# A change to a kernel

A Trainium2 kernel in Tile. Each change is traced through the code before it is run; then its result is given, and at the end why.

## The inputs

From the reference program:

~~~python
D_MODEL = 1024
BATCH = 1
SEQ = 512
DEPTH = 1
HEAD_DIM = 64
BLOCK = 128
EPS = 1e-6
NEG_INF = -1e30
SWA_Q_HEADS = 8
SWA_KV_HEADS = 2
SWA_WINDOW = 128
DIL_PATTERNS = ((128, 1), (512, 4), (2048, 16))
N_DIL = 3
DIL_HEADS = 4
SSM_GROUP = 16
SSM_GROUPS = 32
SSM_WIDTH = SSM_GROUP * SSM_GROUPS
SSM_STATE = 64
DT_MIN = 1e-3
DT_MAX = 1e-1
N_BRANCH = 3
FFN_DIM = 2816
CONV_WIDTH = 3
A_Q = SWA_Q_HEADS * HEAD_DIM
A_KV = SWA_KV_HEADS * HEAD_DIM
B_Q = N_DIL * DIL_HEADS * HEAD_DIM
B_KV = DIL_HEADS * HEAD_DIM
GATE_W = N_BRANCH * D_MODEL
IN_SPLITS = (A_Q, A_KV, A_KV, B_Q, B_KV, B_KV, SSM_WIDTH, GATE_W)
IN_WIDTH = A_Q + 2 * A_KV + B_Q + 2 * B_KV + SSM_WIDTH + GATE_W
kernel_name = "hybrid_swa_dilated_s5_gated_block"
~~~

The reference program's inputs, by name, type and shape:

~~~text
x: float32 [1, 512, 1024]
norm_mix: float32 [1, 1024]
w_in: float32 [1, 1024, 5632]
attn_sinks: float32 [1, 8]
ssm_lambda_re: float32 [1, 32, 64]
ssm_lambda_im: float32 [1, 32, 64]
ssm_log_dt: float32 [1, 32]
ssm_b_re: float32 [1, 32, 64, 16]
ssm_b_im: float32 [1, 32, 64, 16]
ssm_c_re: float32 [1, 32, 16, 64]
ssm_c_im: float32 [1, 32, 16, 64]
ssm_d: float32 [1, 512]
w_glu: float32 [1, 512, 512]
b_glu: float32 [1, 512]
w_branch_a: float32 [1, 512, 1024]
w_branch_b: float32 [1, 256, 1024]
w_branch_c: float32 [1, 512, 1024]
w_out: float32 [1, 1024, 1024]
norm_ffn: float32 [1, 1024]
w_up: float32 [1, 1024, 5632]
conv_w: float32 [1, 3, 5632]
conv_b: float32 [1, 5632]
w_down: float32 [1, 2816, 1024]
norm_final: float32 [1024]
~~~

## The kernel

This version passes the check below. Parts that the changes do not touch are left out, as marked.

~~~python
import math
from contextlib import ExitStack
import concourse.bass as bass
import concourse.tile as tile
from concourse import mybir
from concourse._compat import with_exitstack
from concourse.masks import make_identity
F32 = mybir.dt.float32
F32R = mybir.dt.float32r
I32 = mybir.dt.int32
AF = mybir.ActivationFunctionType
ALU = mybir.AluOpType
AX = mybir.AxisListType
T = 512
DM = 1024
KD = DM // 128
NT = T // 128
FF = 2816
NF = FF // 128
EPS = 1e-6
NEG = -1e30
SCALE = 0.125
C_QA, C_KA, C_VA, C_QD, C_KD, C_VD, C_U, C_G = 0, 512, 640, 768, 1536, 1792, 2048, 2560
@with_exitstack
def hybrid_block(
    ctx: ExitStack,
    tc: tile.TileContext,
    x, norm_mix, w_in, attn_sinks, lam_re, lam_im, log_dt, b_re, b_im, c_re, c_im, d_skip,
    w_glu, b_glu, w_branch_a, w_branch_b, w_branch_c, w_out, norm_ffn, w_up, conv_w, conv_b,
    w_down, norm_final, out,
):
    nc = tc.nc
    V, S, G, PE, SY = nc.vector, nc.scalar, nc.gpsimd, nc.tensor, nc.sync
    ctx.enter_context(tc.manual_schedule())
    const = ctx.enter_context(tc.tile_pool(name="const", bufs=1))
    st = ctx.enter_context(tc.tile_pool(name="st", bufs=4))
    hp_ = ctx.enter_context(tc.tile_pool(name="hT", bufs=1))
    yp = ctx.enter_context(tc.tile_pool(name="y8k", bufs=3))
    sl = ctx.enter_context(tc.tile_pool(name="sl", bufs=46))
    dr = ctx.enter_context(tc.tile_pool(name="dr", bufs=2, space=bass.MemoryType.DRAM))
    psp = ctx.enter_context(tc.tile_pool(name="psp", bufs=2, space=bass.MemoryType.PSUM))
    PSB = {"mm": 2, "sc": 2, "pt": 2, "o": 2}
    def slot(shape, dt=F32, name="s"):
        return sl.tile(shape, dt, tag="s", name=name)
    def y8(shape, dt=F32, name="y"):
        return yp.tile(shape, dt, tag="y8", name=name)
    def bank(tag, shape=(128, 512), name=None):
        return psp.tile(list(shape), F32, tag=tag, bufs=PSB[tag], name=name or tag)
    def cst(shape, name, dt=F32):
        return const.tile(shape, dt, name=name)
    def copy_act(o, i, scale=None):
        if scale is None:
            S.activation(o, i, AF.Copy)
        else:
            S.activation(o, i, AF.Copy, scale=scale)
    class Chunk:
        def __init__(self, loads, pieces):
            self.loads, self.defs, self.p = loads, pieces, {}
            self.own = pieces[0][2] is not None
        def load(self):
            self.raw = st.tile([128, 2048], F32, tag="raw", bufs=2, name="raw")
            for dst, src in self.loads:
                SY.dma_start(dst(self.raw), src)
        def split(self, i, hi_eng=None, lo_eng=None):
            shape, pairs, mk = self.defs[i]
            hi, lo = (mk or piece)(shape, "whi"), (mk or piece)(shape, "wlo")
            for view, src in pairs:
                r = src(self.raw)
                if hi_eng is None:
                    copy_act(view(hi), r)
                else:
                    hi_eng.tensor_copy(view(hi), r)
                (lo_eng or V).tensor_tensor(view(lo), r, view(hi).bitcast(F32), op=ALU.subtract)
            self.p[i] = (hi, lo)
    def piece(shape, tag):
        return st.tile(shape, F32R, tag=tag, name=tag)
    def full(t):
        return t
    def cols(w, c0):
        def v(r):
            return r[:, :].rearrange("p (k n) -> p k n", n=256)
        c = Chunk([(v, w.rearrange("(k p) n -> p k n", p=128)[:, :, c0:c0 + 256])],
                  [([128, 4, 256], [(lambda t: t[:, :, :], lambda r, i=i: v(r)[:, 4 * i:4 * i + 4, :])], None)
                   for i in range(2)])
        c.get = lambda k, a: tuple(t[:, k % 4, a * 128:a * 128 + 128] for t in c.p[k // 4])
        return c
    def qcols(w, cc):
        def v(r):
            return r[:, :].rearrange("p (k g n) -> p k g n", g=2, n=128)
        def src(r, i, j):
            return v(r)[:, 4 * i:4 * i + 4].rearrange("p k g (j d) -> p k j g d", j=2)[:, :, j, :, :]
        loads = []
        for g in range(2):
            c0 = C_QA + g * 256 + cc * 128
            loads.append((lambda r, g=g: v(r)[:, :, g, :],
                          w.rearrange("(k p) n -> p k n", p=128)[:, :, c0:c0 + 128]))
        c = Chunk(loads, [([128, 4, 2, 2, 64],
                           [(lambda t, j=j: t[:, :, j, :, :], lambda r, i=i, j=j: src(r, i, j)) for j in range(2)],
                           None) for i in range(2)])
        c.get = lambda k, a: tuple(t[:, k % 4, a, :, :].rearrange("p g d -> p (g d)") for t in c.p[k // 4])
        return c
    def rows(nk, n, loads):
        pc = 1024 // nk
        def v(r):
            return r[:, :].rearrange("p (k n) -> p k n", n=n)
        c = Chunk([(lambda r, d=d: d(v(r)), s) for d, s in loads],
                  [([128, nk, pc], [(lambda t: t[:, :, :], lambda r, i=i: v(r)[:, :, i * pc:(i + 1) * pc])], None)
                   for i in range(n // pc)])
        def get(k, a):
            o = a * 128 % pc
            return tuple(t[:, k, o:o + 128] for t in c.p[a * 128 // pc])
        c.get = get
        return c
    def krows(w, k0, nk, c0, mk=None):
        def v(r):
            return r[:, 0:nk * 512].rearrange("p (k n) -> p k n", n=512)
        c = Chunk([(v, w.rearrange("(k p) n -> p k n", p=128)[:, k0:k0 + nk, c0:c0 + 512])],
                  [([128, 2, 512], [(lambda t: t[:, :, :], lambda r, i=i: v(r)[:, 2 * i:2 * i + 2, :])], None)
                   for i in range(nk // 2)] if mk is None else
                  [([128, 1, 512], [(lambda t: t[:, :, :], lambda r, i=i: v(r)[:, i:i + 1, :])], mk)
                   for i in range(nk)])
        n = 2 if mk is None else 1
        c.get = lambda k: tuple(t[:, k % n, :] for t in c.p[k // n])
        return c
    def mm3(ps, w, xh, xl, first, last):
        wh, wl = w
        PE.matmul(ps, wh, xh, start=first, stop=False)
        PE.matmul(ps, wh, xl, start=False, stop=False)
        PE.matmul(ps, wl, xh, start=False, stop=last)
    def mm3m(ps, xh, xl, w, first, last):
        wh, wl = w
        PE.matmul(ps, xh, wh, start=first, stop=False)
        PE.matmul(ps, xh, wl, start=False, stop=False)
        PE.matmul(ps, xl, wh, start=False, stop=last)
    def tile_mm(ps, w, c, nk, act, o=slice(0, T)):
        for k in range(nk):
            xh, xl = act(k)
            mm3(ps[:, o], w.get(k, c), xh[:, o], xl[:, o], k == 0, k == nk - 1)
    units = []
    early = {}
    plan = {}
    def add(chunk, fn):
        units.append((chunk, fn))
        return len(units) - 1
    def before(u, *fns):
        plan.setdefault(u, []).extend(fns)
    def run(first, live):
        order, start, last = [], [], {}
        for u, (c, _) in enumerate(units):
            if id(c) not in last:
                order.append(c)
                start.append(u)
            last[id(c)] = u
        state = {"loaded": 1, "live": live}
        done = [0] * len(order)
        done[0] = len(first.defs)
        def load_to(n):
            while state["loaded"] < min(n, len(order)):
                order[state["loaded"]].load()
                state["loaded"] += 1
        def split_to(ci, n):
            if ci >= len(order):
                return
            c = order[ci]
            while done[ci] < min(n, len(c.defs)):
                if not c.own:
                    if state["live"] == 4:
                        return
                    state["live"] += 1
                c.split(done[ci], None, G if c.own and done[ci] % 2 else V)
                done[ci] += 1
            if done[ci] == len(c.defs):
                load_to(ci + 3)
        load_to(3)
        cur = -1
        for u, (c, fn) in enumerate(units):
            ci = order.index(c)
            cur = max(cur, ci)
            split_to(ci, 99)
            assert done[ci] == len(c.defs)
            if cur + 1 < len(order):
                left = len(order[cur + 1].defs) - done[cur + 1]
                split_to(cur + 1, done[cur + 1] - (-left // (start[cur + 1] - u)))
            for c2, n in early.get(u, []):
                split_to(order.index(c2), n)
            for f in plan.get(u, []):
                f()
            fn()
            if last[id(c)] == u and not c.own:
                state["live"] -= len(c.defs)
    queue = []
    deferring = [False]
    def emit(fn):
        if deferring[0]:
            queue.append(fn)
        else:
            fn()
    def pump(n):
        for _ in range(min(n, len(queue))):
            queue.pop(0)()
    def ts(o, i, s1, op0, s2=None, op1=None):
        if op1 is None:
            emit(lambda: V.tensor_scalar(o, i, s1, None, op0=op0))
        else:
            emit(lambda: V.tensor_scalar(o, i, s1, s2, op0=op0, op1=op1))
        return o
    def stt(o, a, s, b, op0, op1):
        emit(lambda: V.scalar_tensor_tensor(o, a, s, b, op0=op0, op1=op1))
        return o
    def tt(o, a, b, op, eng=None):
        emit(lambda: (eng or V).tensor_tensor(o, a, b, op=op))
        return o
    mhalf = cst([128, 1], "mhalf")
    V.memset(mhalf, -0.5)
    warm = cst([128, 1], "warm")
    S.activation(warm, mhalf, AF.Tanh)
    ident = cst([128, 128], "ident")
    make_identity(nc, ident)
    xa = [y8([128, 2, DM], name=f"x{i}") for i in range(2)]
    def load_x(t):
        SY.dma_start(xa[t // 2][:, t % 2, :], x[0, t * 128:(t + 1) * 128, :])
    load_x(0)
    load_x(1)
    vrow = cst([8, 128], "vrow")
    SY.dma_start(vrow, norm_mix.rearrange("o (k p) -> (o k) p", p=128))
    cu = [cols(w_in[0], C_U + c * 256) for c in range(2)]
    cu[0].load()
    prow = cst([48, 128], "prow")
    lrow = cst([48, 2], "lrow")
    SY.dma_start(prow[0:16, :], lam_re.rearrange("o (q g) p -> (o q) (g p)", g=2))
    SY.dma_start(prow[16:32, :], lam_im.rearrange("o (q g) p -> (o q) (g p)", g=2))
    SY.dma_start(lrow[32:48, :], log_dt.rearrange("o (q g) -> (o q) g", g=2))
    load_x(2)
    load_x(3)
    cu[1].load()
    vrow2 = cst([48, 128], "vrow2")
    drow = cst([48, 32], "drow")
    V.memset(vrow2, 0.0)
    SY.dma_start(vrow2[0:8, :], norm_ffn.rearrange("o (k p) -> (o k) p", p=128))
    SY.dma_start(vrow2[8:12, :], b_glu.rearrange("o (k p) -> (o k) p", p=128))
    SY.dma_start(drow[32:48, :], d_skip.rearrange("o (q c) -> (o q) c", c=32))
    braw = [slot([128, 16, 16], name="braw") for _ in range(2)]
    for tl, src in zip(braw, (b_re, b_im)):
        SY.dma_start(tl, src.rearrange("o (q g) p h -> (o g p) q h", g=2))
    craw = [slot([128, 4, 2, 64], name="craw") for _ in range(2)]
    for tl, src in zip(craw, (c_re, c_im)):
        for d in range(2):
            SY.dma_start(tl[:, :, d, :], src.rearrange("o (a b) h p -> (o b h) a p", b=8))
    sink = cst([128, 8], "sink")
    SY.dma_start(sink, attn_sinks.to_broadcast([128, 8]))
    hT = [hp_.tile([128, KD, T], F32R, tag=n, name=n) for n in ("hTh", "hTl")]
    stat = cst([128, 32], "stat")
    def rstd_of(dst, ss):
        V.tensor_scalar(dst, ss, 1.0 / DM, EPS, op0=ALU.mult, op1=ALU.add)
        G.tensor_tensor(dst, dst, mhalf.to_broadcast(list(dst.shape)), op=ALU.pow)
    def to_hT(pair, xs, gcol, dst, tags, hook=lambda: None):
        for kk in range(KD // 2):
            pb = bank(tags[kk % len(tags)], (128, 2, 256), name="nt")
            for a in range(2):
                for t in range(2):
                    k = 2 * kk + a
                    PE.transpose(pb[:, a, t * 128:(t + 1) * 128], xs[t](k), ident)
            o = slice(pair * 256, pair * 256 + 256)
            for k in (2 * kk, 2 * kk + 1):
                S.activation(dst[0][:, k, o], pb[:, k % 2, :], AF.Copy, scale=gcol[:, k:k + 1])
            for k in (2 * kk, 2 * kk + 1):
                V.scalar_tensor_tensor(dst[1][:, k, o], pb[:, k % 2, :], gcol[:, k:k + 1],
                                       dst[0][:, k, o].bitcast(F32), op0=ALU.mult, op1=ALU.subtract)
                hook()
    vcol = cst([128, 8], "vcol")
    vcol2 = cst([128, 48], "vcol2")
    bglu_h = cst([128, 4], "bglu_h")
    def square1(t):
        junk = st.tile([128, DM], F32, tag="whi", name="junk")
        S.activation(junk, xa[t // 2][:, t % 2, :], AF.Square, accum_out=stat[:, t:t + 1])
    def scale1(t):
        xv = xa[t // 2][:, t % 2, :]
        rstd_of(stat[:, 4 + t:5 + t], stat[:, t:t + 1])
        V.tensor_scalar(xv, xv, stat[:, 4 + t:5 + t], None, op0=ALU.mult)
    def trans1(pair, hook=lambda: None):
        to_hT(pair, [lambda k, i=i: xa[pair][:, i, k * 128:(k + 1) * 128] for i in range(2)], vcol[:, 0:8], hT,
              ("pt", "sc", "pt", "sc"), hook)
    def h_act(k):
        return hT[0][:, k, :], hT[1][:, k, :]
    P0_, P1_ = slice(0, 256), slice(256, 512)
    uT = [None]
    ups = {}
    def u_first(c):
        for a in range(2):
            ups[c, a] = bank("mm" if c == 0 else "o")
            for wl in range(2):
                for k in range(KD):
                    w, (xh, xl) = cu[c].get(k, a), h_act(k)
                    if wl:
                        PE.matmul(ups[c, a][:, P0_], w[1], xh[:, P0_], start=False, stop=k == KD - 1)
                    else:
                        PE.matmul(ups[c, a][:, P0_], w[0], xh[:, P0_], start=k == 0, stop=False)
                        PE.matmul(ups[c, a][:, P0_], w[0], xl[:, P0_], start=False, stop=False)
    def u_second(c):
        if c == 0:
            uT[0] = y8([128, 4, T], name="uT")
        for a in range(2):
            tile_mm(ups[c, a], cu[c], a, KD, h_act, P1_)
            copy_act(uT[0][:, 2 * c + a, :], ups[c, a])
    maskA = cst([128, 256], "maskA")
    maskB = cst([128, 256], "maskB")
# ... lines 307 to 310 left out
    def masks_pool():
        G.memset(maskA, 0.0)
        G.memset(maskB, 0.0)
        for m_, strict in ((maskA, 1), (maskB, 0)):
            G.affine_select(out=m_[:, 128:256], in_=m_[:, 128:256], pattern=[[-1, 128]], base=0,
                            channel_multiplier=1, compare_op=ALU.is_ge, fill=NEG)
            G.affine_select(out=m_[:, 0:128], in_=m_[:, 0:128], pattern=[[1, 128]], base=-strict,
                            channel_multiplier=-1, compare_op=ALU.is_ge, fill=NEG)
    def masks_dve():
        V.tensor_reduce(mod4, ident[:, :].rearrange("p (a b) -> p b a", b=4), axis=AX.X, op=ALU.add)
        V.tensor_scalar(mod4, mod4, -1.0, -NEG, op0=ALU.add, op1=ALU.mult)
        V.tensor_tensor(mask2[:, :].rearrange("p (a b) -> p a b", b=4),
                        maskB[:, 128:256].rearrange("p (a b) -> p a b", b=4),
                        mod4[:, None, :].to_broadcast([128, 32, 4]), op=ALU.min)
        V.tensor_scalar(nsink, sink, -1.0, None, op0=ALU.mult)
        V.tensor_reduce(i32, ident[:, :].rearrange("p (b c) -> p c b", c=32), axis=AX.X, op=ALU.add)
    cnt = [0]
    def tiny(n=16, dt=F32):
        cnt[0] += 1
        return cst([128, n], f"t{cnt[0]}", dt)[:, :]
    MUL, ADD, SUB = ALU.mult, ALU.add, ALU.subtract
    MAGIC = 12582912.0
    ex = [tiny() for _ in range(4)]
    exi = tiny(dt=I32)
    def exact_exp(o, i):
        c, k, r, p = ex
        ts(c, i, -87.0, ALU.max, 88.0, ALU.min)
        ts(k, c, 1.0 / math.log(2.0), MUL, MAGIC, ADD)
        ts(k, k, MAGIC, SUB)
        stt(r, k, -0.693359375, c, MUL, ADD)
        stt(r, k, 2.12194440e-4, r, MUL, ADD)
        ts(p, r, 1.0 / 5040.0, MUL)
        for f in (720.0, 120.0, 24.0, 6.0, 2.0, 1.0):
            stt(p, p, 1.0 / f, r, ADD, MUL)
        ts(exi, k, 127.0, ADD, 8388608.0, MUL)
        return stt(o, p, 1.0, exi.bitcast(F32), ADD, MUL)
    def exact_sincos(sn, cs, th):
        k, r, r2, s = ex
        ts(k, th, 2.0 / math.pi, MUL, MAGIC, ADD)
        ts(k, k, MAGIC, SUB)
        stt(r, k, -1.5703125, th, MUL, ADD)
        stt(r, k, -4.837512969970703125e-4, r, MUL, ADD)
# ... lines 353 to 364 left out
        ts(f, f, MAGIC, ADD)
        ts(f, f, MAGIC, SUB)
        q = stt(tiny(), f, -4.0, k, MUL, ADD)
        e1, e2, e3 = (ts(tiny(), q, float(v), ALU.is_equal) for v in (1, 2, 3))
# ... lines 369 to 380 left out
    def cmul(o, a, b, t, eng=None):
        tt(t[0], a[0], b[0], MUL, eng)
        tt(t[1], a[1], b[1], MUL, eng)
        tt(t[2], a[0], b[1], MUL, eng)
        tt(t[3], a[1], b[0], MUL, eng)
        tt(o[0], t[0], t[1], SUB, eng)
        tt(o[1], t[2], t[3], ADD, eng)
    pcol = cst([128, 48], "pcol")
# ... lines 389 to 391 left out
    def bc(v):
        return v[:, :, None].to_broadcast([128, 16, 16])
    def ssm_cols():
        V.tensor_copy(prow[32:48, :].rearrange("q (g p) -> q g p", g=2),
                      lrow[32:48, :, None].to_broadcast([16, 2, 64]))
        pp = bank("o")
        PE.transpose(pp[:, 0:48], prow, ident[0:48, 0:48])
        V.tensor_copy(pcol, pp[:, 0:48])
    def ssm_cols2():
        pp = bank("pt")
        PE.transpose(pp[:, 0:48], vrow2, ident[0:48, 0:48])
        V.tensor_copy(vcol2, pp[:, 0:48])
        V.tensor_scalar(bglu_h, vcol2[:, 8:12], 0.5, None, op0=ALU.mult)
    def ssm_scalars():
# ... lines 406 to 421 left out
        tmp2 = tt(tiny(), nr, li, MUL)
        tt(fi, fi, tmp2, SUB)
        tt(fi, fi, den, MUL)
        tt(mag4, mag, mag, MUL)
        tt(mag4, mag4, mag4, MUL)
        deferring[0] = False
    def ssm_phase():
        ct = [tiny() for _ in range(4)]
        def csq(a):
            o = (tiny(), tiny())
            cmul(o, a, a, ct, G)
            return o
        pw = [csq(csq((cs, sn)))]
        for _ in range(6):
            pw.append(csq(pw[-1]))
        te, ta = slot([128, 2, 16, 16], name="eb"), slot([128, 2, 16, 8], name="ea")
        tc_ = slot([128, 4, 16, 8], name="esc")
# ... lines 439 to 449 left out
    def ssm_b():
        deferring[0] = True
        W.append(y8([128, 2, 4, 16, 16], name="W"))
        wt.extend(slot([128, 2, 16, 16], name="wt") for _ in range(2))
        cmul([W[0][:, i, 3] for i in range(2)], [b[:, :, :] for b in braw], [bc(fr), bc(fi)],
             [t[:, i] for t in wt for i in range(2)])
        for tau in (2, 1, 0):
            cmul([W[0][:, i, tau] for i in range(2)], [W[0][:, i, tau + 1] for i in range(2)], [bc(ar), bc(ai)],
                 [t[:, i] for t in wt for i in range(2)])
        deferring[0] = False
    def ssm_c():
        v0 = slot([128, 2, 16, 16], name="V0")
        for i in range(2):
# ... lines 463 to 466 left out
            for g in range(2):
                copy_act(v0[64 * g:64 * g + 64, i], pbv[64 * g:64 * g + 64, :, g, :])
        V0.extend(v0[:, i] for i in range(2))
        DI.append(slot([128, 16, 32], name="DI"))
        tt(DI[0], i32[:, None, :].to_broadcast([128, 16, 32]), dcol[:, :, None].to_broadcast([128, 16, 32]), MUL)
        for i in range(2):
            for g in range(2):
                p = slice(64 * g, 64 * g + 64)
                copy_act(V0b[i][p, :, g, :], V0[i][p], scale=None if i == 0 else -1.0)
    def ssm_cpow():
        Vw.append(y8([128, 2, 4, 16, 16], name="Vw"))
        vt = [slot([128, 2, 16, 16], name="vt") for _ in range(2)]
        prev = V0
        for k in range(4):
            nxt = [Vw[0][:, i, k] for i in range(2)]
            cmul(nxt, prev, [bc(ar), bc(ai)], [t[:, i] for t in vt for i in range(2)], G)
            prev = nxt
            if k in (2, 3):
                yield
    INJ, OB, TZ, US, BDs = {}, {}, {}, {}, []
    def expand(dst, src, j, scale=None):
        for g in range(2):
            p = slice(64 * g, 64 * g + 64)
            copy_act(dst[p, :, :, g, :], src[p].rearrange("p k (t j) h -> p t k j h", j=4)[:, :, :, j, :], scale=scale)
    def ssm_bd(j):
        for i in range(2):
            expand(BDs[j % 2][i], W[0][:, i], j)
        US[j] = slot([128, 4, 128], name="us")
        for tau in range(4):
            V.tensor_copy(US[j][32 * tau:32 * tau + 32],
                          uT[0][32 * j:32 * j + 32].rearrange("p t (c a) -> p t c a", a=4)[:, :, :, tau])
    def ssm_inj(j):
        bd = BDs[j % 2]
        INJ[j] = [slot([128, 4, 128], name="inj") for _ in range(2)]
        for i in range(2):
            pb = bank("pt")
            for t in range(4):
                PE.transpose(pb[:, t * 128:(t + 1) * 128],
                             bd[i][:, t].rearrange("p k g h -> p (k g h)"), ident)
            copy_act(INJ[j][i][:, :, :], pb[:, :].rearrange("p (t c) -> p t c", t=4))
        pk = bank("o", (128, 4, 32))
        for t in range(4):
# ... lines 509 to 512 left out
        for ti in range(4):
            for to in range(ti + 1, 4):
                b = 3 - (to - ti)
                copy_act(tz[32 * ti:32 * ti + 32, :, to, :], pk[32 * b:32 * b + 32, :, :])
        for ti in range(4):
            tt(tz[32 * ti:32 * ti + 32, :, ti, :], pk[96:128, :, :],
               DI[0][96:128].rearrange("p (t j) c -> p t j c", j=4)[:, :, j, :], ADD)
    def ssm_ob(j):
        for i in range(2):
            expand(OB[j][i], Vw[0][:, i], j, None if i == 0 else -1.0)
    yS = []
    Es, Xs, A4s = {}, {}, {}
    def ssm_e(j):
        def v(tab):
            return tab.rearrange("p (t j) b -> p t j b", j=4)[:, :, j, :]
        b = [v(t)[:, :, None, :].to_broadcast([128, 4, 8, 16]) for t in eb]
        a = [v(t)[:, :, :, None].to_broadcast([128, 4, 8, 16]) for t in ea]
        E = [slot([128, 4, 8, 16], name="E") for _ in range(2)]
        t0 = slot([128, 4, 8, 16], name="et")
        tt(E[0], b[0], a[0], MUL, G)
        tt(t0, b[1], a[1], MUL, G)
        tt(E[0], E[0], t0, SUB, G)
        tt(E[1], b[0], a[1], MUL, G)
        tt(t0, b[1], a[0], MUL, G)
# ... lines 537 to 541 left out
    def ssm_m1(j):
# ... lines 543 to 545 left out
        for i in range(2):
            pb = bank("sc", (128, 4, 128))
            for t in range(4):
                PE.matmul(pb[:, t, :], inj[i][:, t, :], US[j][:, t, :], start=True, stop=True)
            s.append(pb[:, :, :].rearrange("p t c -> p (t c)"))
        a, b, zr, zi = (slot([128, 512], name="z")[:, :] for _ in range(4))
        tt(zr, s[0], Er, MUL)
# ... lines 553 to 555 left out
        tt(zr, zr, a, ADD, G)
        tt(zi, zi, b, SUB, G)
        a4 = A4s.pop(j)[:, :, :].rearrange("p t c -> p (t c)")
        V.tensor_tensor_scan(a, a4, zr, 0.0, op0=MUL, op1=ADD)
        V.tensor_tensor_scan(b, a4, zi, 0.0, op0=MUL, op1=ADD)
        X = [slot([128, 4, 128], name="X") for _ in range(2)]
        x3 = slot([128, 512], name="xt")[:, :]
        def sh(v):
            return v.rearrange("p (t c) -> p t c", c=128)[:, :, 0:127]
# ... lines 565 to 567 left out
        tt(x3, b, Ei, MUL)
        tt(X[0][:, :, 1:128], sh(zr), sh(x3), SUB, G)
        tt(zi, a, Ei, MUL)
        tt(b, b, Er, MUL)
        tt(X[1][:, :, 1:128], sh(zi), sh(b), ADD, G)
        Xs[j] = X
    def ssm_m2(j):
        if not yS:
            yS.append(y8([128, 4, T], name="yS"))
        X, tz, us, ob = Xs.pop(j), TZ.pop(j), US.pop(j), OB.pop(j)
        py = bank("o", (128, 4, 128))
# ... lines 579 to 583 left out
        for tau in range(4):
# ... lines 585 to 587 left out
            else:
                copy_act(o, py[32 * tau:32 * tau + 32])
    def to_nat(src, name, strided=False):
        pb = bank("pt")
        v = src[:, :].rearrange("p (i r) -> p r i", r=4) if strided else src[:, :].rearrange("p (b i) -> p b i", b=4)
        for b in range(4):
            PE.transpose(pb[:, b * 128:(b + 1) * 128], v[:, b, :], ident)
        o = slot([128, 4, 128], name=name)
        copy_act(o, pb[:, :].rearrange("p (b c) -> p b c", b=4))
        return o
    proj = {}
    def proj_unit(chunk, a, key):
        def fn():
            ps = bank("mm")
            tile_mm(ps, chunk, a, KD, h_act)
            proj[key] = slot([128, T], name="pj")
            copy_act(proj[key], ps)
        return add(chunk, fn)
    ya = []
    VA = []
    def attn_a(i):
# ... lines 609 to 612 left out
        P = {}
# ... lines 614 to 639 left out
        yield
        if not ya:
            ya.extend(y8([128, 4, T], F32R, name=f"ya{n}") for n in range(2))
        po = bank("o")
        for kb in range(nk):
            pTs = []
            for g in range(2):
# ... lines 647 to 649 left out
                pT = slot([128, T], name="pTA")
                copy_act(pT, pb)
                pTs.append(pT)
            yield
            for g in range(2):
# ... lines 655 to 657 left out
        o = slice(i * 128, i * 128 + 128)
        copy_act(ya[0][:, :, o], pov)
        tt(ya[1][:, :, o], pov, ya[0][:, :, o].bitcast(F32), SUB)
        yield
    zh, zl, yc = {}, {}, []
    GC = math.sqrt(2.0 / math.pi)
    def gelu(t):
        y = yS[0][:, t, :]
        a = slot([128, T], name="ge")
        S.activation(a, y, AF.Square, scale=math.sqrt(0.044715))
        stt(a, a, 1.0, y, ADD, MUL)
        yield
        S.activation(a, a, AF.Tanh, scale=GC)
        stt(y, a, 1.0, y, ADD, MUL)
        yield
        zh[t], zl[t] = slot([128, T], F32R, name="zh"), slot([128, T], F32R, name="zl")
        copy_act(zh[t], y)
        tt(zl[t], y, zh[t][:, :].bitcast(F32), SUB)
        yield
    def glu_unit(chunk, t):
        def fn():
            if not yc:
                yc.extend(y8([128, 4, T], F32R, name=f"yc{i}") for i in range(2))
            ps = bank("mm")
            tile_mm(ps, chunk, t, 4, lambda k: (zh[k], zl[k]))
            a = slot([128, T], name="gl")
            S.activation(a, ps, AF.Tanh, bias=bglu_h[:, t:t + 1], scale=0.25)
            stt(a, a, 1.0, yS[0][:, t, :], ADD, MUL)
            copy_act(yc[0][:, t, :], a, scale=0.25)
            stt(yc[1][:, t, :], a, 0.25, yc[0][:, t, :].bitcast(F32), MUL, SUB)
        return add(chunk, fn)
    yb = {}
    VB = {}
    def r4(v):
        return v.rearrange("p (i r) -> p r i", r=4)
    def attn_b(hp):
# ... lines 694 to 725 left out
        d1 = dr.tile([T, 4], F32, tag="d1", name="d1")
        nlp = cst([128, 4, 2, 2], f"nlpB{hp}")
        SQ = G
# ... lines 729 to 762 left out
        ew = cst([128, 3, 8], f"ewB{hp}")
        tt(ew, mn[:, None, :].to_broadcast([128, 3, 8]), nf, SUB)
        S.activation(ew, ew, AF.Exp)
        tt(lf, lf, ew, MUL)
# ... lines 767 to 770 left out
        d2 = dr.tile([T, 2], F32, tag="d2", name="d2")
# ... lines 772 to 786 left out
        for e in range(2):
# ... lines 788 to 790 left out
            pT = slot([128, T], name="pTB")
            copy_act(pT, pb)
            pTs.append(pT)
        for i in range(4):
            for e in range(2):
# ... lines 796 to 803 left out
        for kb in range(2):
            pTs = []
            first = 1 if kb == 0 else 0
            for e in range(2):
# ... lines 808 to 811 left out
                pT = slot([128, T], name="pTB")
                copy_act(pT[:, first * 128:], pb[:, first * 128:])
                pTs.append(pT)
            yield
            for i in range(first, 4):
# ... lines 817 to 819 left out
                              VB[hp][0][:, vb, 64 * e:64 * e + 64], pTs[e][:, i * 128:(i + 1) * 128],
                              start=False, stop=(kb == 1 and i == 3), skip_group_check=True)
        yb[hp] = [slot([128, T], F32R, name="yb") for _ in range(2)]
        copy_act(yb[hp][0], po)
        tt(yb[hp][1], po, yb[hp][0][:, :].bitcast(F32), SUB)
        yield
    m, th = {}, {}
    def gate_unit(chunk, a, b, d):
        def fn():
            ps = bank("mm")
            tile_mm(ps, chunk, a, KD, h_act)
            t = slot([128, T], name="th")
            S.activation(t, ps, AF.Tanh, scale=0.5)
            if b == 0:
                m[d] = t
            else:
                th[b, d] = t
        return add(chunk, fn)
    def gate_chunks(b):
        return [cols(w_in[0], C_G + b * DM + c * 256) for c in range(4)]
    mh, ml = {}, {}
    def branch_unit(chunk, a, nk, act, b, d):
        def fn():
            ps = bank("mm" if b == 0 or d % 4 < 2 else "o", name="mm")
            tile_mm(ps, chunk, a, nk, act)
            if b == 0:
                stt(m[d], m[d], 1.0, ps, ADD, MUL)
                return
            t = th.pop((b, d))
            stt(t, t, 1.0, ps, ADD, MUL)
            tt(m[d], m[d], t, ADD, G if b == 1 or d < 7 else V)
            if b == 2:
                if d:
                    mix(d - 1)
                if d == 7:
                    mix(d)
        return add(chunk, fn)
    def mix(d):
        mh[d], ml[d] = slot([128, T], F32R, name="mh"), slot([128, T], F32R, name="ml")
        copy_act(mh[d], m[d], scale=0.5)
        stt(ml[d], m[d], 0.5, mh[d][:, :].bitcast(F32), MUL, SUB)
    def branch_units(nk, loads, act, b):
        n = 2048 // nk
        us_ = []
        for c in range(DM // n):
            ch = rows(nk, n, loads(c * n, n))
            for a in range(n // 128):
                us_.append(branch_unit(ch, a, nk, act, b, c * (n // 128) + a))
        return us_
    x1 = []
    acc = {}
    ssq, fss = cst([128, 16], "ssq"), cst([128, 16], "fss")
    xs = {}
    h2 = []
    def h2_act(k):
        return h2[0][:, k, :], h2[1][:, k, :]
    def residual(t, half, ps, sq):
        o = slice(half * 512, half * 512 + 512)
        v = x1[t // 2][:, t % 2, o]
        tt(v, v, ps, ADD)
        S.activation(ps, v, AF.Square, accum_out=sq[:, half * 4 + t:half * 4 + t + 1])
    def rms(t, sq):
        r = sq[:, 8 + t:9 + t]
        tt(r, sq[:, t:t + 1], sq[:, 4 + t:5 + t], ADD)
        rstd_of(r, r)
        return r
    def out_unit(chunk, pair, half, ci, last):
        def fn():
            if not x1:
                x1.extend(y8([128, 2, DM], name=f"x1{i}") for i in range(2))
                for t in range(NT):
                    SY.dma_start(x1[t // 2][:, t % 2, :], x[0, t * 128:(t + 1) * 128, :])
            toks = (2 * pair, 2 * pair + 1)
            first = ci == (0 if half == 0 else 0)
            order = [(t, k) for k in range(4) for t in toks]
            if first:
                for t in toks:
                    acc[t] = bank(("sc", "o") [half] if pair == 0 else ("sc", "mm")[half], name="acc")
            if ci == 1:
                order = [(t, k) for t in toks for k in range(4)]
            for t, k in order:
                kk = ci * 4 + k
                o = slice(t * 128, t * 128 + 128)
                mm3m(acc[t], mh[kk][:, o], ml[kk][:, o], chunk.get(k), kk == 0, kk == KD - 1)
                if kk == KD - 1:
                    residual(t, half, acc[t], ssq)
                    if last:
                        r = rms(t, ssq)
                        xs[t] = [slot([128, 512], name="xs") for _ in range(2)]
                        for hf in range(2):
                            ts(xs[t][hf], x1[t // 2][:, t % 2, hf * 512:hf * 512 + 512], r, MUL)
        return fn
    def norm2(pair, tags):
        if not h2:
            h2.extend(hp_.tile([128, KD, T], F32R, tag=n, name=n + "2") for n in ("hTh", "hTl"))
        to_hT(pair, [lambda k, x_=xs[2 * pair + i]: x_[k // 4][:, k % 4 * 128:k % 4 * 128 + 128] for i in range(2)],
              vcol2[:, 0:8], h2, tags)
    cpar = cst([128, 4, NF * 2], "cpar")
    cws = []
    def conv_load():
        for i in range(2):
            cws.append(slot([88, 128], name="cw"))
            for a in range(2):
                k = 2 * i + a
                src = conv_w[0, k] if k < 3 else conv_b[0]
                SY.dma_start(cws[i][44 * a:44 * a + 44, :], src.rearrange("(k p) -> k p", p=128))
    def conv_params():
        for i in range(2):
            pb = bank("pt")
            PE.transpose(pb[:, 0:88], cws[i], ident[0:88, 0:88])
            V.tensor_copy(cpar[:, 2 * i:2 * i + 2, :].rearrange("p a k -> p (a k)"), pb[:, 0:88])
    def conv(dst, ps, f):
        S.activation(dst, ps, AF.Identity, bias=cpar[:, 3, f:f + 1], scale=cpar[:, 2, f:f + 1])
        stt(dst[:, 1:T], ps[:, 0:T - 1], cpar[:, 1, f:f + 1], dst[:, 1:T], MUL, ADD)
        stt(dst[:, 2:T], ps[:, 0:T - 2], cpar[:, 0, f:f + 1], dst[:, 2:T], MUL, ADD)
    gh, gl, cc = {}, {}, {}
    fps = {}
    def up_use(c, a, val):
        ps = fps.pop((c, a, val))
        if c not in cc:
            cc[c] = y8([128, 4, T], name="cc")
        t = cc[c]
        f = 2 * c + a
        if not val:
            conv(t[:, a, :], ps, f)
            S.activation(t[:, a, :], t[:, a, :], AF.Silu)
            return
        v = t[:, 2 + a, :]
        conv(v, ps, NF + f)
        tt(v, v, t[:, a, :], MUL)
        gh[f], gl[f] = slot([128, T], F32R, name="gh"), slot([128, T], F32R, name="gl")
        copy_act(gh[f], v)
        tt(gl[f], v, gh[f][:, :].bitcast(F32), SUB)
    def up_unit(chunk, c, a, val, o, tag):
        def fn():
            if o.start == 0:
                fps[c, a, val] = bank(tag, name="up")
            tile_mm(fps[c, a, val], chunk, a, KD, h2_act, o)
            if o.stop == T:
                up_use(c, a, val)
        return fn
    gfin = []
    def load_gfin():
        gfin.append(hp_.tile([128, DM], F32, tag="hTh", name="gfin"))
        SY.dma_start(gfin[0], norm_final[None, :].to_broadcast([128, DM]))
    DTAG = (("mm", "mm", "o", "o"), ("sc", "sc", "pt", "pt"))
    def down_unit(chunk, half, k0, n):
        def fn():
            if k0 == 0:
                for t in range(NT):
                    acc[t] = bank(DTAG[half][t], name="acc")
            order = [(t, k) for k in range(n) for t in range(NT)]
            if k0 + n == NF:
                order = [(t, k) for t in range(NT) for k in range(n)]
            for t, k in order:
                o = slice(t * 128, t * 128 + 128)
                kk = k0 + k
                mm3m(acc[t], gh[kk][:, o], gl[kk][:, o], chunk.get(k), kk == 0, kk == NF - 1)
                if kk == NF - 1:
                    residual(t, half, acc[t], fss)
                    if half == 1:
                        r = rms(t, fss)
                        row = x1[t // 2][:, t % 2, :]
                        for hf in range(2):
                            o = slice(hf * 512, hf * 512 + 512)
                            stt(row[:, o], row[:, o], r, gfin[0][:, o], MUL, MUL)
                            SY.dma_start(out[0, t * 128:(t + 1) * 128, o], row[:, o])
        return fn
    wup = bank("o", name="wup")
    for i in range(44):
        PE.transpose(wup[:, 0:128], ident, ident)
    square1(0)
    scale1(0)
    square1(1)
    scale1(1)
    masks_pool()
    for i in range(2):
        V0b.append(slot([128, 16, 2, 16], name="V0b"))
        G.memset(V0b[i], 0.0)
    for j in range(2):
        BDs.append([slot([128, 4, 4, 2, 16], name="bd") for _ in range(2)])
        for i in range(2):
            G.memset(BDs[j][i], 0.0)
    pv = bank("o")
    PE.transpose(pv[:, 0:8], vrow, ident[0:8, 0:8])
    V.tensor_copy(vcol, pv[:, 0:8])
    ssm_scalars()
    cu[0].split(0, None, G)
    trans1(0)
    cu[0].split(1, V, V)
    square1(2)
    square1(3)
    u_first(0)
    scale1(2)
    scale1(3)
    cu[1].split(0, V, G)
    cu[1].split(1, V, G)
    ssm_cols()
    V.tensor_copy(vrow2[32:48, :].rearrange("q (b c) -> q b c", b=4), drow[32:48, None, :].to_broadcast([16, 4, 32]))
    trans1(1, lambda: pump(2))
    for j in range(4):
        OB[j] = [slot([128, 4, 4, 2, 16], name="ob") for _ in range(2)]
        TZ[j] = slot([128, 4, 4, 32], name="tz")
        for t in (*OB[j], TZ[j]):
            G.memset(t, 0.0)
    masks_dve()
    u_first(1)
    ssm_cols2()
    ssm_c()
    pump(36)
    u_second(0)
    add(cu[1], lambda: u_second(1))
    for c in range(2):
        ch = qcols(w_in[0], c)
        for a in range(2):
            proj_unit(ch, a, ("qA", 2 * c + a))
    ch = cols(w_in[0], C_KA)
    proj_unit(ch, 0, "kA")
    proj_unit(ch, 1, "vA")
    for c, ch in enumerate(gate_chunks(0)):
        for a in range(2):
            gate_unit(ch, a, 0, 2 * c + a)
    for c0, key in ((C_KD, lambda a: ("kB", a)), (C_QD, lambda a: ("qB", 0, a)), (C_VD, lambda a: ("vB", a)),
                    (C_QD + 256, lambda a: ("qB", 1, a)), (C_QD + 512, lambda a: ("qB", 2, a))):
        ch = cols(w_in[0], c0)
        for a in range(2):
            proj_unit(ch, a, key(a))
    def loads_a(c0, n):
        v = w_branch_a[0].rearrange("(g j d) n -> g d j n", g=2, j=4)
        return [(lambda r, g=g: r[64 * g:64 * g + 64, :, :], v[g][:, :, c0:c0 + n]) for g in range(2)]
    branch_units(4, loads_a, lambda k: (ya[0][:, k, :], ya[1][:, k, :]), 0)
    for c, ch in enumerate(gate_chunks(1)):
        for a in range(2):
            gate_unit(ch, a, 1, 2 * c + a)
    gc = gate_chunks(2)
    for c, ch in enumerate(gc[:2]):
        for a in range(2):
            gate_unit(ch, a, 2, 2 * c + a)
    ch = rows(4, 512, [(lambda r: r, w_glu[0].rearrange("(k p) n -> p k n", p=128))])
    for t in range(4):
        glu_unit(ch, t)
    wb = w_branch_b[0].rearrange("(k p) n -> p k n", p=128)
    branch_units(2, lambda c0, n: [(lambda r: r, wb[:, :, c0:c0 + n])], lambda k: (yb[k][0], yb[k][1]), 1)
    for c, ch in enumerate(gc[2:]):
        for a in range(2):
            gate_unit(ch, a, 2, 4 + 2 * c + a)
    wc = w_branch_c[0].rearrange("(k p) n -> p k n", p=128)
    branch_units(4, lambda c0, n: [(lambda r: r, wc[:, :, c0:c0 + n])],
                 lambda k: (yc[0][:, k, :], yc[1][:, k, :]), 2)
    u_out = len(units)
    mk = lambda shape, tag: slot(shape, F32R, name="wo")
    ko = [krows(w_out[0], 4 * (i % 2), 4, 512 * (i // 2), mk if i < 2 else None) for i in range(4)]
    for pair, half, last in ((0, 0, False), (0, 1, True), (1, 1, False), (1, 0, True)):
        for ci in range(2):
            add(ko[2 * half + ci], out_unit(ko[2 * half + ci], pair, half, ci, last))
    for u, i, n in ((63, 0, 1), (64, 0, 2), (65, 0, 3), (66, 0, 4), (66, 1, 1), (67, 1, 2), (68, 1, 3), (69, 1, 4),
                    (69, 2, 1), (70, 2, 2), (71, 3, 1), (72, 3, 2)):
        early.setdefault(u, []).append((ko[i], n))
    u_up = len(units)
    for c in range(NF // 2):
        cg, cv = cols(w_up[0], c * 256), cols(w_up[0], FF + c * 256)
        for o in ((P0_, P1_) if c == 0 else (slice(0, T),)):
            for val, ch in enumerate((cg, cv)):
                for a in range(2):
                    add(ch, up_unit(ch, c, a, val, o, ("mm", "o")[val]))
    u_down = len(units)
    for half in range(2):
        k0 = 0
        for n in (2, 4, 4, 4, 4, 4):
            ch = krows(w_down[0], k0, n, half * 512)
            add(ch, down_unit(ch, half, k0, n))
            k0 += n
    def st_(g):
        return lambda: next(g)
    CP = ssm_cpow()
    A = [attn_a(i) for i in range(4)]
    B = [attn_b(i) for i in range(2)]
    before(0, lambda: pump(99), ssm_b, lambda: pump(6), ssm_phase)
    before(1, lambda: pump(9))
    before(2, lambda: pump(9))
    before(3, lambda: ssm_bd(0))
    before(4, lambda: ssm_inj(0), lambda: ssm_bd(1), lambda: ssm_e(0), st_(CP))
    before(5, lambda: ssm_inj(1), lambda: ssm_bd(2))
    before(6, lambda: ssm_inj(2), lambda: ssm_bd(3), lambda: ssm_m1(0), st_(CP), lambda: ssm_e(1))
    before(7, lambda: ssm_inj(3), st_(A[0]))
    before(8, lambda: VA.append(to_nat(proj["vA"], "VA")), lambda: ssm_ob(0), st_(A[0]))
    before(9, lambda: ssm_m2(0), lambda: ssm_ob(1), lambda: ssm_m1(1), lambda: ssm_e(2))
    before(10, lambda: ssm_ob(2), st_(A[0]), st_(A[1]))
    before(11, lambda: ssm_ob(3), st_(A[0]), st_(A[1]))
    before(12, lambda: ssm_m2(1), lambda: ssm_m1(2), lambda: ssm_e(3))
    before(13, st_(A[1]), st_(A[2]))
    before(14, st_(A[1]), st_(A[2]))
    before(15, st_(A[1]), lambda: ssm_m2(2), lambda: ssm_m1(3))
    before(16, st_(A[2]), st_(A[3]))
    before(17, st_(A[2]), st_(A[3]))
    before(18, st_(A[2]), lambda: ssm_m2(3))
    before(19, st_(A[3]))
    before(20, st_(A[3]), lambda: VB.setdefault(0, [to_nat(proj["vB", 0], "VB0")]))
    before(21, st_(A[3]), lambda: VB[0].append(to_nat(proj["vB", 0], "VB1", True)))
    before(22, lambda: VB.setdefault(1, [to_nat(proj["vB", 1], "VB0")]))
    before(23, lambda: VB[1].append(to_nat(proj["vB", 1], "VB1", True)))
    for u, h in ((25, 0), (26, 0), (28, 0), (30, 0), (31, 1), (32, 1), (33, 0), (34, 1), (35, 0), (36, 0), (36, 1),
                 (37, 0), (38, 0), (39, 1), (41, 1), (42, 1), (43, 1), (44, 1)):
        before(u, st_(B[h]))
    for t in range(4):
        g = gelu(t)
        for i in range(3):
            before(37 + t + i, st_(g))
    before(27, conv_load)
    before(30, conv_params)
    before(u_out + 5, lambda: norm2(0, ("pt", "o", "pt", "o")))
    before(u_up + 2, lambda: norm2(1, ("pt", "sc", "pt", "sc")))
    before(u_down + 1, load_gfin)
    run(cu[1], 2)
_INS = ['x', 'norm_mix', 'w_in', 'attn_sinks', 'ssm_lambda_re', 'ssm_lambda_im', 'ssm_log_dt', 'ssm_b_re',
        'ssm_b_im', 'ssm_c_re', 'ssm_c_im', 'ssm_d', 'w_glu', 'b_glu', 'w_branch_a', 'w_branch_b', 'w_branch_c',
        'w_out', 'norm_ffn', 'w_up', 'conv_w', 'conv_b', 'w_down', 'norm_final']
_OUTS = [((1, 512, 1024), 'float32')]
def kernel(**inputs):
    import numpy as _np
    import concourse.bacc as _bacc
    import concourse.tile as _tile
    from concourse import mybir as _mybir
    from concourse.bass_utils import run_bass_kernel_spmd as _run
    nc = _bacc.Bacc("TRN2", target_bir_lowering=False, num_devices=1)
    arrays, args = {}, []
    for name in _INS:
        a = _np.ascontiguousarray(inputs[name])
        arrays[f"in_{name}_dram"] = a
        args.append(nc.dram_tensor(f"in_{name}_dram", a.shape, _mybir.dt.from_np(a.dtype), kind="ExternalInput").ap())
    for i, (shape, dtype) in enumerate(_OUTS):
        dt = _mybir.dt.from_np(_np.dtype(dtype))
        args.append(nc.dram_tensor(f"out_{i}_dram", shape, dt, kind="ExternalOutput").ap())
    with _tile.TileContext(nc) as tc:
        hybrid_block(tc, *args)
    r = _run(nc, [arrays], core_ids=[0])
    return r.results[0]["out_0_dram"]
~~~

## The check

Each version is built for the chip and then run in the instruction-level simulator with its race detector on. The run must end, and the outputs must be finite and agree with the reference within bounds. A version can fail by a data race, a semaphore race, a deadlock, NaN or inf, wrong values, a read of memory that it has not written, or a refusal by the build. The simulator fills memory that was never written with NaN and refuses most reads of bytes that still belong to an earlier tile. Tile gives a tile its slot at its first write; tiles of one tag take their slots in the order in which the code first writes them, while other ready work may be reordered; a deadlock over slots is found when the kernel is built.

## Change 1, to the kernel above

~~~diff
--- before.py
+++ after.py
@@ -138,6 +138,7 @@
             mm3(ps[:, o], w.get(k, c), xh[:, o], xl[:, o], k == 0, k == nk - 1)
     units = []
     early = {}
+    later = []
     plan = {}
     def add(chunk, fn):
         units.append((chunk, fn))
@@ -183,7 +184,9 @@
                 split_to(cur + 1, done[cur + 1] - (-left // (start[cur + 1] - u)))
             for c2, n in early.get(u, []):
                 split_to(order.index(c2), n)
-            for f in plan.get(u, []):
+            fs = list(later)
+            later.clear()
+            for f in plan.get(u, []) + fs:
                 f()
             fn()
             if last[id(c)] == u and not c.own:
@@ -942,14 +945,16 @@
         f = 2 * c + a
         if not val:
             conv(t[:, a, :], ps, f)
-            S.activation(t[:, a, :], t[:, a, :], AF.Silu)
+            later.append(lambda: S.activation(t[:, a, :], t[:, a, :], AF.Silu))
             return
         v = t[:, 2 + a, :]
         conv(v, ps, NF + f)
-        tt(v, v, t[:, a, :], MUL)
-        gh[f], gl[f] = slot([128, T], F32R, name="gh"), slot([128, T], F32R, name="gl")
-        copy_act(gh[f], v)
-        tt(gl[f], v, gh[f][:, :].bitcast(F32), SUB)
+        def product():
+            tt(v, v, t[:, a, :], MUL)
+            gh[f], gl[f] = slot([128, T], F32R, name="gh"), slot([128, T], F32R, name="gl")
+            copy_act(gh[f], v)
+            later.append(lambda: tt(gl[f], v, gh[f][:, :].bitcast(F32), SUB))
+        later.append(product)
     def up_unit(chunk, c, a, val, o, tag):
         def fn():
             if o.start == 0:
@@ -1127,6 +1132,7 @@
             before(37 + t + i, st_(g))
     before(27, conv_load)
     before(30, conv_params)
+    before(u_out + 2, lambda: S.activation(warm, mhalf, AF.Silu))
     before(u_out + 5, lambda: norm2(0, ("pt", "o", "pt", "o")))
     before(u_up + 2, lambda: norm2(1, ("pt", "sc", "pt", "sc")))
     before(u_down + 1, load_gfin)
~~~

### Trace

1. The diff, hunk by hunk.
- Hunk 1 adds an empty list `later`.
- Hunk 2, in `run`: `fs = list(later)`, `later.clear()`, then `plan.get(u, []) + fs` is called before `fn()`.
- Hunk 3, in `up_use`: the Silu on `t[:, a, :]` (tile `cc`, tag "y8") goes to `later`. The product, `gh[f]` and `gl[f]` (tag "s") move into `product`, which is itself deferred, and the `gl` subtraction is deferred once more from inside it.
- Hunk 4 adds a Silu from `mhalf` to `warm`, both [128, 1] SBUF, at unit `u_out + 2`.

2. Hunks 1 and 2: can a deferred function be lost or run twice? `fs` is a copy and the list is cleared before any call, so something appended while `fs` runs waits for the next unit, and something appended in `fn()` waits for the next unit too. After the last up unit there are 12 down units, so the queue drains. `plan.get(u, []) + fs` builds a new list and leaves `plan` untouched. This closes.

3. Do the closures bind late to a wrong value? `t`, `f`, `v`, `a` are locals of one call of `up_use`, and no loop in it rebinds them. `product` assigns `gh[f]` and `gl[f]` by item, so the outer dictionaries are used. Each call keeps its own values.

4. Order of the work per column pair. For c > 0 the units are: A (gate a=0), B (gate a=1), C (value a=0), D (value a=1).
- A: `conv` into `t[:, 0]`; Silu queued.
- B: Silu of a=0 is emitted; then `conv` into `t[:, 1]`; Silu queued.
- C: Silu of a=1; then `conv` into `t[:, 2]`; `product(2c)` queued.
- D: `product(2c)` emits the multiply and `gh[2c]`, queues the `gl[2c]` subtraction; then `conv` into `t[:, 3]`; `product(2c+1)` queued.
- Next A: `gl[2c]`, then `product(2c+1)` with `gh[2c+1]`, queueing the `gl[2c+1]` subtraction; then its own `fn()`.
- Next B: `gl[2c+1]`, then the Silu of the new pair.
Each Silu comes before its multiply, so the values are the same as before.

5. Are `gh` and `gl` present for the down units? At unit `u_down`, `fs` holds the `gl[20]` subtraction and `product(21)`, and the down unit with `k0 = 0`, `n = 2` reads only indices 0 and 1. `gl[21]` is emitted at `u_down + 1`. It is read by the last unit of the half, `k0 = 18`, `n = 4`, at `u_down + 5`. No key is missing and no unwritten tile is read.

6. PSUM lifetimes: `conv` still reads `ps` inside `up_use`, and nothing deferred reads `ps`. The "mm" and "o" banks are freed as early as before.

7. Tag "y8" lifetimes: `yp` has `bufs=3`. In `out_unit`, `x1` takes two y8 tiles, `y8([128, 2, DM], name=f"x1{i}") for i in range(2)`, and `residual` in the down units still reads and writes both. So two of the three slots are held to the end. `cc[c] = y8([128, 4, T], name="cc")` has exactly one slot: `cc[c+1]` can start only when every access to `cc[c]` is finished.

8. First transition, c=0 to c=1, by hand. For c=0 the P1 half runs A, B, C, D with `o.stop == T`. D queues `product(1)`. Unit A of c=1 (value False, a=0) first emits `gl[0]`, then `tt(v, v, t[:, 1, :], MUL)` on V and `copy_act(gh[1], v)` on S, and puts `tt(gl[1], v, gh[1]..., SUB)` into `later`. Here `v` is `cc[0][:, 3, :]`, so that subtraction still has to read `cc[0]`.

9. The same unit then runs `fn()`: the matmuls, then `up_use(1, 0, 0)`. It makes `cc[1]` and calls `conv`, whose first line is the first write of `cc[1]`: `S.activation(dst, ps, AF.Identity, ...)`. That write needs the slot of `cc[0]`, whose release waits for all its readers, the `gl[1]` subtraction included. The same `conv` then emits two `stt` on V that read and write `dst`, so they wait for that activation.

10. Unit B of c=1 emits the `gl[1]` subtraction afterwards, on V (`tt` without an engine argument). V's stream in code order is: multiply for f=1, `stt` and `stt` of `conv` for `cc[1]`, then the `gl[1]` subtraction. The Trainium skill states that the VectorE queue is strict FIFO. So the activation waits for the subtraction, the subtraction stands behind the `stt`, and the `stt` waits for the activation: a closed cycle.

11. Can the cycle be avoided by moving the subtraction up? Its inputs are ready after `gh[1]`, and it is the next first write of tag "s", so a scheduler free to reorder V could place it before the `stt`. The code enters `tc.manual_schedule()`, which points to the written order being kept. That is the one uncertainty. In the old code the subtraction of f=1 was emitted in unit D, before `cc[1]` was written, so no such reordering was needed.

12. The middle and last transitions: c=5 to c=6 has the same shape with `gl[11]` against `cc[6]`. After c=10 no further `cc` follows, so the last trip is harmless. The even `gl[2c]` is also harmless, being emitted at the head of A, before `conv`.

13. Tag "s" has 46 slots; the order of first writes is gh[2c], gl[2c], gh[2c+1], gl[2c+1], as before. The count of 44 `gh` and `gl` tiles is unchanged. This closes.

14. Hunk 4: `warm` was written earlier by the Tanh and is read by nobody; `mhalf` is set by `V.memset`. ScalarE may read and write SBUF, so the operands are legal. It changes only which table set is active.

15. Weighing: values, names, PSUM and tag "s" hold. The single-slot `cc` tile is the fault: its successor's first write comes before the predecessor's last reader in code order, with V's FIFO closing the loop. It should be met already at c=1, during slot assignment in the build. The forecast is a deadlock, with the remaining doubt being a scheduler that hoists the ready subtraction.

Verdict before the run: it deadlocks (chance of passing: 14 in 100).

### Result

The version deadlocked.

~~~text
DeadlockException: Deadlock detected!
Tile raw_4557 (needed by I-4558, InstDMACopy from kernel.py::63) is waiting for a slot of tag 'raw' (without tag= or offset=, a tile's tag is its name) of pool 'st' (bufs=2); all of that tag's slots are held by raw_4277, raw_4482.
Tile cc_4549 (needed by I-4550, InstActivation from kernel.py::935) is waiting for a slot of tag 'y8' of pool 'y8k' (bufs=3); all of that tag's slots are held by cc_4414, x10_3929, x11_3930.
If the tiles on a line above must be live at the same time, raise bufs= for their tag or give some of them another tag.
  line 1159, in kernel: with _tile.TileContext(nc) as tc:
~~~

## Trying a fix

Steps 8 to 10 found it: `cc_4549`, presumably `cc[1]`, waits for `cc_4414`, whose last reader is the queued `gl` subtraction for odd `f`; `x10_3929` and `x11_3930` fill the other slots. That subtraction must be emitted before the next `conv`. The `raw_4557` wait likely follows.

~~~diff
--- before.py
+++ after.py
@@ -954,5 +954,10 @@
             gh[f], gl[f] = slot([128, T], F32R, name="gh"), slot([128, T], F32R, name="gl")
             copy_act(gh[f], v)
-            later.append(lambda: tt(gl[f], v, gh[f][:, :].bitcast(F32), SUB))
+            def low():
+                tt(gl[f], v, gh[f][:, :].bitcast(F32), SUB)
+            if a:
+                low()
+            else:
+                later.append(low)
         later.append(product)
     def up_unit(chunk, c, a, val, o, tag):
~~~

For odd `f`, the subtraction now follows its `gh` copy inside `product`, at the head of the next pair's first unit, before `conv` writes the new `cc`. Every wait for the y8 slot then points backward in code order. Even `f` and the Silu stay deferred. First writes under tag "s" keep their order and their count of 44, and `gl[21]` arrives at `u_down`. A second fault hidden behind the raw wait is the small remaining risk. Chance of passing: 93 in 100.

The patched version passed the check.

The pass bears out the cause; the `raw` wait went away with it. The patch cures the fault by emission order; it was not run on a chip. It gives up the later unit for the odd-`f` subtraction, while even `f`, the products and the Silu stay deferred. The cause's "must be emitted before the next `conv`" is stricter than the rule: with three y8 slots and a new `cc` tile for each pair, the subtraction must not stand behind that `conv`'s `stt` on V's queue. Another engine for the subtraction, or a larger `bufs` on `yp`, is another place to break the cycle; both are untried, and the room for the larger `bufs` is not shown.

## Why change 1 failed

The deciding rule comes from the check and the message: a tile takes its slot at its first write, and waits while all its tag's slots are held. If no other slot of the tag can come free, a reader emitted after that write, on an in-order queue behind work that depends on the write, can therefore never free the slot. Before the change, `up_use` emitted the subtraction at once, so each `cc` had its last reader before its successor's first write.

On a chip. The build stops while the instructions are being ordered, so no program exists and nothing reaches a chip.

The trace in hindsight. Step 10 decided it, with steps 7 to 9 supplying the slot count and the late reader.

Step 11 left open whether the ready subtraction would be hoisted, taking `tc.manual_schedule()` as a sign that the written order is kept. The result settles that doubt: the build stopped. The trace did not foresee the accompanying wait of tag "raw". It named no second fault, and the pass of the patched version showed none.

To carry over. When the last read of a tile is moved later in the code under a manual schedule, count the free slots of its tag and check whether the successor's first write, and the work that waits for it on the reader's in-order engine, now come before that read.
